# Two-layer model block: gated recurrence, differential attention and routed experts

A Trainium2 kernel in raw Bass, and a series of changes to it. Each change is traced through the code, then its result is given.

The kernel runs `DEPTH` = 2 layers over 640 tokens, and each engine has its own program with a loop over the layers. The sync engine brings weights into slots, the tensor engine multiplies and transposes into PSUM banks, and the scalar and vector engines evacuate the results and, with the gpsimd engine, transform them. Each token then goes to two of 16 experts; rows beyond 128 per expert go to as many as nine overflow blocks, which run under `If(nov > j)` with an `Else` that keeps the semaphore counts in step. Expert outputs pass through `exp_dram` and are gathered back by `posi`. Order between engines comes from counting semaphores, whose thresholds inside the layer loops grow with the layer, and order within an engine from drains and waits.

## The inputs

The reference program's inputs, by name, type and shape:

~~~text
x_prompt: float32 [1, 128, 1024]
x_sample: float32 [1, 512, 1024]
c: float32 [1, 1024]
cache_k: float32 [1, 2, 128, 4, 2, 64]
cache_v: float32 [1, 2, 128, 4, 128]
state_hgrn: float32 [1, 2, 2, 4, 64, 64]
c_ctx: float32 [1024]
w_ada: float32 [2, 1024, 6144]
b_ada: float32 [2, 6144]
w_in: float32 [2, 1024, 3584]
w_out: float32 [2, 1024, 1024]
diff_lambda: float32 [2, 4, 64]
attn_norm_g: float32 [2, 128]
mlp_ln_g: float32 [2, 256]
mlp_ln_b: float32 [2, 256]
w_spatial: float32 [2, 4, 128, 128]
b_spatial: float32 [2, 4, 128]
hgrn_lb: float32 [2, 2, 256]
hgrn_norm_g: float32 [2, 256]
ln_g: float32 [2, 2, 1024]
ln_b: float32 [2, 2, 1024]
w_router: float32 [1024, 16]
router_bias: float32 [16]
w_gate: float32 [2, 16, 1024, 512]
w_up: float32 [2, 16, 1024, 512]
w_down: float32 [2, 16, 512, 1024]
~~~

## The kernel

This version passes the check below. Parts that the changes do not touch are left out, as marked.

~~~python
import math
from contextlib import ExitStack
import concourse.bass as bass
from concourse import mybir
from concourse.alu_op_type import AluOpType as ALU
ACT = mybir.ActivationFunctionType
AXX = mybir.AxisListType.X
F32 = mybir.dt.float32
I32 = mybir.dt.int32
U8 = mybir.dt.uint8
P = 128
D = 1024
DEPTH = 2
NT = 5
T = NT * P
KD = D // P
NIN = 3584
HA = 4
DQ = 64
SCALE = DQ ** -0.5
HC = 4
LEVELS = [64, 32, 16, 8, 4, 2, 1]
NL = len(LEVELS)
GB = 4
NE = 16
DFF = 512
OVB = 9
NB = NE + OVB
NEG = 1e30
ALPHA = (2 * DEPTH) ** 0.25
EPS = 1e-5
W = 512
SLOT = KD * W
COLS = {"F": 2304, "Q": 2816, "I": 2048, "G": 3328, "UV": 1536, "VA": 1024, "KA": 512, "QA": 0}
N_PJ, N_PJA, N_PJV, N_TR = 45, 25, 20, 30
C_ID, C_TRI, C_W4, C_W16, C_E128, C_J, C_TOK, C_COS, C_SIN, C_SCAN, C_END = (
    0, 128, 384, 388, 404, 420, 429, 434, 690, 946, 1591)
def nth(l, per, n):
    return l * per + n
def loadsA(l, j, uses):
    return l * (192 if j == 2 else 176) + (128 + 16 * uses + (16 if j == 2 else 0))
def lam_init(l):
    return 0.8 - 0.6 * math.exp(-0.3 * l)
def build_program(nc, A):
    with ExitStack() as ctx:
        def sb(name, shape, dt=F32):
            return ctx.enter_context(nc.sbuf_tensor("sb_" + name, shape, dt))
        def sem(name):
            return ctx.enter_context(nc.semaphore(name))
        def dram(name, shape):
            return nc.dram_tensor(name, shape, F32, kind="Internal").ap()
# ... lines 52 to 67 left out
        psum = ctx.enter_context(nc.psum_tensor("psum", [P, 4096], F32))
        ident = cst[:, C_ID:C_ID + P]
        ar = arena
        def view(off, n, pattern=None, **kw):
            v = ar[:, off:off + n]
            return v.rearrange(pattern, **kw) if pattern else v
        HG = 5120
# ... lines 75 to 77 left out
        BW = NT * (P + 1)
# ... lines 79 to 86 left out
        AT = view(HG + 12825, 2560, "p (r h t) -> p r h t", r=2, h=2)
        AT2 = view(HG + 12825, 2560)
        S = view(HG + 15385, 1792, "p (r s e) -> p r s e", r=2, s=7)
# ... lines 90 to 119 left out
        def slotA(j):
            return wA[:, j * SLOT:(j + 1) * SLOT]
        def slotB(j):
            return ar[:, wB + j * SLOT:wB + (j + 1) * SLOT]
        def bank(i, n=512):
            return psum[:, i * 512:i * 512 + n]
# ... lines 126 to 129 left out
        def sm(n):
            o[0] += n
            return small[:, o[0] - n:o[0]]
# ... lines 133 to 153 left out
        novi = ismall[:, 36:37]
        bexi = ismall[:, 40:40 + OVB]
        R = [view(25884 + 80 * i, 80, "p (t e) -> p t e", t=NT) for i in range(12)]
        R9 = view(25884 + 960, OVB * NE, "p (j e) -> p j e", j=OVB)
        R9s = view(25884 + 960 + 144, OVB)
        lamb = view(12288, DEPTH * 4 * 64, "p (l f d) -> p l f d", l=DEPTH, f=4)
        lamp = view(13312, DEPTH * 2 * 64, "p (l f d) -> p l f d", l=DEPTH, f=2)
        x_in, consts, lam_in = sem("x_in"), sem("consts"), sem("lam_in")
        bias_in = sem("bias_in")
        cond_ready, ada_mm, ada_free = sem("cond_ready"), sem("ada_mm"), sem("ada_free")
        ada_ready, mod_out = sem("ada_ready"), sem("mod_out")
        zero_ready, zero_out = sem("zero_ready"), sem("zero_out")
        pe_setup, lb_exp, setup_done = sem("pe_setup"), sem("lb_exp"), sem("setup_done")
# ... lines 167 to 205 left out
        PRE = 2
        def until(eng, signal, n):
            eng.wait_ge(signal, n)
            eng.sem_inc(passed[eng.engine], 1)
        def in_block(l, c0, w=W):
            return bass.AP(A["w_in"].tensor, l * (D * NIN) + c0, [[NIN, P], [P * NIN, KD], [1, w]])
        def out_block(l, c0):
            return bass.AP(A["w_out"].tensor, l * (D * D) + c0, [[D, P], [P * D, KD], [1, W]])
        def gate_up(name, l, e):
            return bass.AP(A[name].tensor, (l * NE + e) * (D * DFF), [[DFF, P], [P * DFF, KD], [1, DFF]])
        def down(l, e):
            return bass.AP(A["w_down"].tensor, (l * NE + e) * (D * DFF), [[D, P], [P * D, 4], [1, D]])
        def rows(name, off, n):
            return bass.AP(A[name].tensor, off, [[0, P], [1, n]])
        def mod_rows(l, m, n):
            return bass.AP(mod_dram.tensor, l * (12 * D) + m * D, [[0, P], [6 * D, 2], [1, n * D]])
        def s3(v, k=KD):
            return v.rearrange("p (k c) -> p k c", k=k)
        block = ctx.enter_context(nc.Block())
        @block.sync
        def _(sp):
            sp.dma_start(condT[:], A["condT"]).then_inc(bias_in, 16)
            sp.dma_start(mrow, bass.AP(A["b_ada"].tensor, 0, [[0, 2], [1, DEPTH * 6 * D]])).then_inc(bias_in, 16)
            with sp.Fori(0, DEPTH) as la:
                with sp.Fori(0, 4) as i:
                    for j in range(3):
                        until(sp, ada_mm, la * 12 + i * 3 + j + 1)
                        src = bass.AP(A["w_ada"].tensor, la * (6 * D * D) + (i * (3 * W) + j * W),
                                      [[6 * D, P], [P * 6 * D, KD], [1, W]])
                        sp.dma_start(s3(slotA(j)), src).then_inc(landedA[j], 16)
            with sp.Fori(0, DEPTH) as l:
                order = ["F", "Q", "I", "UV", "VA", "KA", "QA"]
                until(sp, slots_free, l + 1)
                for b, nm in enumerate(order):
                    if b >= 3:
                        until(sp, pj_done, nth(l, N_PJ, 5 * (b - 2)))
                    dst = s3(slotA(b % 3))
                    if nm == "I":
                        sp.dma_start(dst[:, :, 0:256], in_block(l, COLS["I"], 256)).then_inc(landedA[2], 16)
                        sp.dma_start(dst[:, :, 256:512], in_block(l, COLS["G"], 256)).then_inc(landedA[2], 16)
                    else:
                        sp.dma_start(dst, in_block(l, COLS[nm])).then_inc(landedA[b % 3], 16)
                for half in range(2):
                    b = 7 + half
                    until(sp, pj_done, nth(l, N_PJ, 5 * (b - 2)))
                    sp.dma_start(s3(slotA(b % 3)), out_block(l, half * W)).then_inc(landedA[b % 3], 16)
                until(sp, pj_done, nth(l, N_PJ, N_PJ))
                with sp.Fori(0, NE // 2) as i:
                    for p in range(2):
                        slot, landed = ((slotA, landedA), (slotB, landedB))[p]
                        until(sp, gate_done, nth(l, NE, i * 2 + p + PRE - 1))
                        sp.dma_start(s3(slot(0)), gate_up("w_gate", l, i * 2 + p)).then_inc(landed[0], 16)
                        until(sp, up_done, nth(l, NE, i * 2 + p + PRE - 1))
                        sp.dma_start(s3(slot(1)), gate_up("w_up", l, i * 2 + p)).then_inc(landed[1], 16)
                        until(sp, y_done, nth(l, 2 * NE, i * 4 + 2 * p + 2))
                        sp.dma_start(s3(slot(2), 4), down(l, i * 2 + p)).then_inc(landed[2], 16)
                until(sp, y_done, nth(l, 2 * NE, 2 * NE + 2 * PRE))
                until(sp, pos_ready, l + 1)
                nov = sp.value_load(novi[0:1, :], min_val=0, max_val=OVB)
                with sp.Fori(0, OVB) as j:
                    with sp.If(nov > j):
                        until(sp, ov_pe, l * (6 * OVB) + j * 6 + 1)
                        ex = sp.value_load(bexi[0:1, bass.ds(j, 1)], min_val=0, max_val=NE - 1)
                        sp.dma_start(s3(slotA(0)), gate_up("w_gate", l, ex)).then_inc(ov_w, 16)
                        sp.dma_start(s3(slotA(1)), gate_up("w_up", l, ex)).then_inc(ov_w, 16)
                        sp.dma_start(s3(slotA(2), 4), down(l, ex)).then_inc(ov_w, 16)
                        until(sp, ov_w, l * (48 * OVB) + j * 48 + 48)
                    with sp.Else():
                        sp.sem_inc(ov_w, 48)
            until(sp, x_ready, DEPTH + 1)
            sp.dma_start(A["y"].rearrange("(t p) d -> p t d", p=P), x[:]).then_inc(out_y, 16)
            until(sp, out_y, 16)
            until(sp, out_k, 16 * DEPTH)
            until(sp, out_v, 16 * DEPTH)
            until(sp, out_s, 128 * DEPTH)
        @block.tensor
        def _(pe):
# ... lines 283 to 300 left out
            with pe.Fori(0, DEPTH) as l:
                pe.wait_ge(x_ready, l + 1)
                def tile_transposes(n, chunks):
                    for half in range(2):
                        if n > 0:
                            pe.wait_ge(tr_evac, nth(l, N_TR, 2 * n - 1 + half))
                        for q in range(4):
                            mm = pe.transpose(bank(6 + half)[:, q * P:(q + 1) * P], chunks[4 * half + q], ident)
                        mm.then_inc(tr_done, 1)
# ... lines 310 to 313 left out
                def bank_free(n):
                    if 3 <= n < N_PJA + 3:
                        pe.wait_ge(pjA, nth(l, N_PJA, n - 2))
                    elif n >= N_PJA + 3:
                        pe.wait_ge(pjV, nth(l, N_PJV, n - 2 - N_PJA))
                def landed(b):
                    pe.wait_ge(landedA[b % 3], loadsA(l, b % 3, b // 3 + 1))
# ... lines 321 to 330 left out
                def tokens_unit(b, t):
                    w, n = s3(slotA(b % 3)), 5 * b + t
                    bank_free(n)
                    for k in range(KD):
                        mm = pe.matmul(bank(n % 3), hT[:, k, t * P:(t + 1) * P], w[:, k, :],
                                       start=k == 0, stop=k == KD - 1)
                    mm.then_inc(pj_done, 1)
# ... lines 338 to 341 left out
                def U(h):
                    return psum[:, (3 + 2 * h) * 512:(3 + 2 * h) * 512 + T]
# ... lines 344 to 407 left out
                def rope_transposes(u):
                    bk = bank(7 if u % 2 else 6)
                    pe.wait_ge(r_ready, nth(l, 10, u + 1))
                    if u >= 2:
                        pe.wait_ge(r_evac, nth(l, 10, u - 1))
                    for q in range(4):
                        mm = pe.transpose(bk[:, q * P:(q + 1) * P], nat[:, u % 2, q * P:(q + 1) * P], ident)
                    mm.then_inc(r_tr, 1)
# ... lines 416 to 422 left out
                def region(n):
                    return psum[:, (n % 2) * 1536:(n % 2) * 1536 + 1280]
                def keys(t):
                    return (640, 768, [5]) if t == 0 else (0, 640, list(range(5)))
# ... lines 427 to 474 left out
                for t in range(NT):
                    pe.wait_ge(tr_evac, nth(l, N_TR, 2 * NT + 2 * t + 2))
                    for half in range(2):
# ... lines 478 to 481 left out
                        for k in range(KD):
                            mm = pe.matmul(bank(n % 3), hT[:, k, t * P:(t + 1) * P], w[:, k, :],
                                           start=k == 0, stop=k == KD - 1)
                        mm.then_inc(pj_done, 1)
                for t in range(NT):
                    pe.wait_ge(h_ready, nth(l, 2 * NT, NT + t + 1))
                    tile_transposes(2 * NT + t, [hh[:, t % 2, k * P:(k + 1) * P] for k in range(KD)])
                    pe.wait_ge(tr_evac, nth(l, N_TR, 4 * NT + 2 * t + 2))
                    for k in range(KD):
                        mm = pe.matmul(bank(3)[:, t * NE:(t + 1) * NE], hTt[:, k, :], rw[:, k, :],
# ... lines 492 to 494 left out
                M = R[0]
# ... lines 496 to 506 left out
                def gather_transposed(p, src, s0, s1):
                    for half in range(2):
                        for q in range(4):
                            k = 4 * half + q
                            mm = pe.transpose(bank(6 + half)[:, q * P:(q + 1) * P], src[:, k * P:(k + 1) * P], ident)
                        mm.then_inc(s0 if half == 0 else s1, 1)
# ... lines 513 to 554 left out
                with pe.Fori(0, OVB) as j:
                    with pe.If(nov > j):
                        pe.wait_ge(ov_g, l * (16 * OVB) + j * 16 + 16)
                        for half in range(2):
                            for q in range(4):
# ... lines 560 to 582 left out
                        pe.sem_inc(ov_pe, 6)
                pe.drain()
                pe.sem_inc(slots_free, 1)
        @block.scalar
        def _(act):
            act.dma_start(cst[:], A["cst"]).then_inc(consts, 16)
            act.dma_start(masks[:], A["masks"]).then_inc(consts, 16)
            act.dma_start(rw[:], A["w_router"].rearrange("(k p) e -> p k e", p=P)).then_inc(consts, 16)
            act.dma_start(rbias[:], rows("router_bias", 0, NE)).then_inc(consts, 16)
            act.dma_start(lbt, A["lbT"]).then_inc(consts, 16)
            act.dma_start(lamb, bass.AP(A["diff_lambda"].tensor, 0, [[0, P], [1, DEPTH * 256]])
                          .rearrange("p (l f d) -> p l f d", l=DEPTH, f=4)).then_inc(lam_in, 16)
            act.dma_start(x[:], A["x"].rearrange("(t p) d -> p t d", p=P)).then_inc(x_in, 16)
            act.wait_ge(bias_in, 32)
            act.activation(condT[:], condT[:], ACT.Silu).then_inc(cond_ready, 1)
            act.wait_ge(lbs_ready, 1)
            act.activation(lbx, lbx, ACT.Exp)
            act.activation(lams, lams, ACT.Exp).then_inc(lb_exp, 1)
            act.wait_ge(zero_ready, 2)
            act.dma_start(idt_dram.rearrange("(b r) o -> b (r o)", r=P), zrow).then_inc(zero_out, 16)
            act.dma_start(exp_dram[NE * P:, :].rearrange("(b r) d -> r b d", r=P),
                          yb[0].unsqueeze(1).to_broadcast([P, OVB, D])).then_inc(zero_out, 16)
            act.wait_ge(ada_ready, 1)
            act.dma_start(mod_dram.rearrange("l y d -> y l d"),
                          mrow.rearrange("y (l d) -> y l d", l=DEPTH)).then_inc(mod_out, 16)
            act.wait_ge(mod_out, 16)
            act.wait_ge(zero_out, 32)
            with act.Fori(0, DEPTH) as l:
                act.wait_ge(x_ready, l + 1)
                act.dma_start(ishift.rearrange("p y m d -> p y (m d)"), mod_rows(l, 0, 2)).then_inc(m01_in, 16)
                act.dma_start(gate_mod[:], mod_rows(l, 2, 1)).then_inc(m2_in, 16)
                act.dma_start(ag, rows("attn_norm_g", l * 128, 128)).then_inc(prm_in, 16)
                act.dma_start(hg, rows("hgrn_norm_g", l * 256, 256)).then_inc(prm_in, 16)
# ... lines 616 to 619 left out
                def tile_evac(n, dst):
                    for half in range(2):
                        act.wait_ge(tr_done, nth(l, N_TR, 2 * n + half + 1))
                        act.activation(dst[:, 4 * half:4 * half + 4, :],
                                       bank(6 + half).rearrange("p (k t) -> p k t", k=4), ACT.Copy).then_inc(tr_evac, 1)
                for t in range(NT):
                    tile_evac(t, hT[:, :, t * P:(t + 1) * P])
                def unit_ready(n):
                    act.wait_ge(pj_done, nth(l, N_PJ, n + 1))
                    return bank(n % 3)
                for b, dst, fn in ((0, kf, ACT.Sigmoid), (1, qf, ACT.Copy)):
                    for c in range(5):
# ... lines 632 to 634 left out
                        else:
                            a = act.activation(dst[:, :, 0:P], pb.rearrange("p (c t) -> p c t", c=4), fn)
                        a.then_inc(pjA, 1)
                plan = [(0, [10, 11, 12, 13, 14]), (2, [15, 16]), (1, [17, 18]), (3, [19])]
                for ci, (c, units) in enumerate(plan):
# ... lines 640 to 647 left out
                    for n in units:
# ... lines 649 to 652 left out
                        else:
                            a = act.activation(uv[:, t, :], pb, ACT.Gelu_apprx_tanh)
                        a.then_inc(pjA, 1)
                    for j in range(NL):
                        act.wait_ge(D_ready, nth(l, 32, 8 * ci + j + 1))
                        act.activation(Eb[:, j % 2], Eb[:, j % 2], ACT.Exp).then_inc(E_ready, 1)
                    act.wait_ge(Q_ready, nth(l, 32, 8 * ci + 6))
                    act.wait_ge(K_ready, nth(l, 32, 8 * ci + 6))
                    beta = bsum[:, c, :, 1:P + 1] if c < 2 else bsum[:, c, :, 0:P]
                    act.activation(Eb[:, 1].rearrange("p (w t) -> p w t", w=NT), beta, ACT.Exp).then_inc(E_ready, 1)
                    act.wait_ge(D_ready, nth(l, 32, 8 * ci + 8))
                    act.activation(Eb[:, 0], Eb[:, 0], ACT.Exp).then_inc(E_ready, 1)
                    act.activation(eB[:, c, :], bsum[:, c, :, P], ACT.Exp).then_inc(E_ready, 1)
                    act.wait_ge(ke_t, nth(l, 4, ci + 1))
                    act.activation(KEn.rearrange("p w d -> p (w d)"), psum[:, 1536:1536 + T], ACT.Copy).then_inc(ke_evac, 1)
                    if c >= 2:
                        act.wait_ge(s_ready, nth(l, 4, ci + 1))
                        for h in range(2):
                            for dr in range(2):
                                dst = bass.AP(A["new_s"].tensor, l * 32768 + (dr * 16384 + (c - 2 + c - 2 + h) * 4096), [[64, 64], [1, 64]])
                                act.dma_start(dst, S[64 * h:64 * h + 64, dr, (1, 0)[dr], 64 * h:64 * h + 64]).then_inc(out_s, 16)
                act.wait_ge(hg_done, l + 1)
                act.wait_ge(out_s, l * 128 + 128)
                act.dma_start(kT[:, :, 0:P], bass.AP(A["kcT"].tensor, l * 65536, [[512, P], [P, 4], [1, P]])).then_inc(kv_in, 16)
                act.dma_start(vv[:, 0, :], bass.AP(A["cache_v"].tensor, l * 65536, [[512, P], [1, 512]])).then_inc(kv_in, 16)
                for t in range(NT):
                    pb = unit_ready(20 + t)
                    act.activation(vv[:, 5 if t == 0 else t, :], pb, ACT.Copy).then_inc(pjA, 1)
                act.wait_ge(pjA, nth(l, N_PJA, 21))
                act.dma_start(bass.AP(A["new_v"].tensor, l * 65536, [[512, P], [1, 512]]), vv[:, 5, :]).then_inc(out_v, 16)
                for u in range(10):
# ... lines 684 to 694 left out
                def exps(n):
                    nk = P if n < 4 else T
                    act.wait_ge(nm_ready, nth(l, 20, n + 1))
                    for m in range(2):
                        a = act.activation(Pb[:, n % 2, m, 0:nk], psum[:, (n % 2) * 1536 + m * 640:(n % 2) * 1536 + m * 640 + nk],
                                           ACT.Exp, bias=negm[:, 2 * n + m:2 * n + m + 1], scale=SCALE,
                                           accum_out=Z[:, 2 * n + m:2 * n + m + 1])
                    a.then_inc(p_ready, 1)
                exps(0)
                for n in range(20):
# ... lines 705 to 708 left out
                    if n >= 2:
                        act.wait_ge(pv_done, nth(l, 20, n - 1))
                    act.activation(pdT[:, n % 2, 0:nk], psum[:, (n % 2) * 1536:(n % 2) * 1536 + nk], ACT.Copy).then_inc(at_evac, 1)
                act.wait_ge(mix_ready, l + 1)
                act.dma_start(lnb[:, 0, :], rows("ln_g", l * 2048, D)).then_inc(ln1_in, 16)
                act.dma_start(lnb[:, 1, :], rows("ln_b", l * 2048, D)).then_inc(ln1_in, 16)
                act.dma_start(shift2.rearrange("p y m d -> p y (m d)"), mod_rows(l, 3, 2)).then_inc(m34_in, 16)
                for t in range(NT):
                    tile_evac(NT + t, hT[:, :, t * P:(t + 1) * P])
                act.wait_ge(pjV, nth(l, N_PJV, N_PJV))
                act.dma_start(gate_mod[:], mod_rows(l, 5, 1)).then_inc(m5_in, 16)
                for t in range(NT):
                    act.wait_ge(h_ready, nth(l, 2 * NT, NT + t + 1))
# ... lines 722 to 730 left out
                with act.Fori(0, NE // 2) as i:
# ... lines 732 to 740 left out
                    act.wait_ge(yA_evac, nth(l, NE, i * 2 + 2))
                    act.dma_start(bass.AP(exp_dram.tensor, i * (2 * P * D), [[D, P], [1, D]]), yb[0]).then_inc(y_stored[0], 16)
                    for half in range(2):
                        act.wait_ge(y_done, nth(l, 2 * NE, i * 4 + 3 + half + 2 * PRE))
                        if half == 0:
                            act.wait_ge(y_stored[1], l * 128 + i * 16 + 16)
                        act.activation(yb[1][:, half * W:(half + 1) * W], bank(4 + half), ACT.Copy).then_inc(yB_evac, 1)
                    act.wait_ge(yB_evac, nth(l, NE, i * 2 + 2 + 2))
                    act.dma_start(bass.AP(exp_dram.tensor, i * (2 * P * D) + P * D, [[D, P], [1, D]]), yb[1]).then_inc(y_stored[1], 16)
                until(act, y_stored[0], l * 128 + 144)
                until(act, pos_ready, l + 1)
                nov = act.value_load(novi[0:1, :], min_val=0, max_val=OVB)
                with act.Fori(0, OVB) as j:
                    with act.If(nov > j):
                        act.wait_ge(ov_pe, l * (6 * OVB) + j * 6 + 2)
                        act.activation(xgT[0], psum[:, 3072:4096].rearrange("p (k t) -> p k t", k=KD), ACT.Copy).then_inc(ov_act, 1)
                        act.wait_ge(ov_pe, l * (6 * OVB) + j * 6 + 3)
                        act.activation(sg[0], bank(0), ACT.Silu).then_inc(ov_act, 1)
                        act.wait_ge(ov_pe, l * (6 * OVB) + j * 6 + 5)
                        act.activation(aT[0], bank(6).rearrange("p (k t) -> p k t", k=4), ACT.Copy).then_inc(ov_act, 1)
                        act.wait_ge(ov_pe, l * (6 * OVB) + j * 6 + 7)
                        act.activation(yb[0], psum[:, 2048:3072], ACT.Copy).then_inc(ov_act, 1)
                        act.wait_ge(ov_act, l * (4 * OVB) + j * 4 + 4)
                        act.dma_start(bass.AP(exp_dram.tensor, j * (P * D) + NE * P * D, [[D, P], [1, D]]), yb[0]).then_inc(ov_st, 16)
                        until(act, ov_st, l * (16 * OVB) + j * 16 + 16)
                    with act.Else():
                        act.drain()
                        act.sem_inc(ov_act, 4)
                        act.sem_inc(ov_st, 16)
        @block.gpsimd
        def _(gp):
            gp.memset(mhalf, -0.5)
            gp.memset(zrow, 0.0).then_inc(zero_ready, 1)
            gp.memset(yb[0], 0.0).then_inc(zero_ready, 1)
            with gp.Fori(0, DEPTH) as l:
                until(gp, x_ready, l + 1)
                def inv_sqrt(n, dst, src):
                    until(gp, var_ready, nth(l, 5, n))
                    gp.tensor_scalar(dst, src, EPS, None, ALU.add)
                    gp.drain()
                    gp.tensor_tensor(dst, dst, mhalf[:, 0:dst.shape[1]], ALU.pow).then_inc(rstd_ready, 1)
                order = [0, 2, 1, 3]
                for ci, c in enumerate(order):
                    if ci % 2 == 0:
                        if ci:
                            until(gp, o_mm, nth(l, 4, 2))
                        else:
                            until(gp, tr_done, nth(l, N_TR, 10))
                        gp.memset(AT2, 0.0).then_inc(at_zero, 1)
                    until(gp, k_ready, nth(l, 4, ci + 1))
                    for j in range(1, NL + 1):
                        until(gp, E_ready, nth(l, 40, 10 * ci + j))
                        if ci or j > 1:
                            until(gp, lv_mm, nth(l, 64, 16 * ci + 2 * j - 2))
                        gp.tensor_tensor(Kb[:, j % 2], kf[:, c], Eb[:, (j - 1) % 2], ALU.mult).then_inc(K_ready, 1)
                    until(gp, E_ready, nth(l, 40, 10 * ci + (9 if c < 2 else 8)))
                    until(gp, K_ready, nth(l, 32, 8 * ci + 7))
                    gp.tensor_tensor(kf[:, c], kf[:, c], Eb[:, 0 if c < 2 else 1], ALU.mult).then_inc(K_ready, 1)
                inv_sqrt(1, rstd, mv[:, :, 1])
                inv_sqrt(2, rs, ms)
                inv_sqrt(3, rs, ms)
                inv_sqrt(4, rstd, mv[:, :, 1])
                until(gp, pos_ready, l + 1)
                for t in range(NT):
                    for q in range(2):
                        gp.indirect_dma_start(idt_dram, bass.IndirectOffsetOnAxis(ap=posi[:, t, q:q + 1], axis=0),
                                              cst[:, C_TOK + t:C_TOK + t + 1], None).then_inc(id_scat, 16)
                until(gp, id_scat, l * 160 + 160)
                until(gp, h_stored[0], l * 48 + 48)
                until(gp, h_stored[1], l * 32 + 32)
                gp.dma_start(idrow, idt_dram.rearrange("(b r) o -> b (r o)", r=P)).then_inc(id_row, 16)
                until(gp, ids_ready, l + 1)
                with gp.Fori(0, NE // 2) as i:
# ... lines 814 to 821 left out
                with gp.Fori(0, OVB) as j:
                    with gp.If(nov > j):
                        until(gp, ov_pe, l * (6 * OVB) + j * 6 + 1)
                        gp.tensor_copy(ismall[:, 62:63], ismall[:, bass.ds(j + (10 + NE), 1)])
                        gp.drain()
                        gp.indirect_dma_start(xg[0], None, tok_dram,
                                              bass.IndirectOffsetOnAxis(ap=ismall[:, 62:63], axis=0)).then_inc(ov_g, 16)
                    with gp.Else():
                        gp.dma_start(spare[0:1, bass.ds(j, 1)], idt_dram[0:1, :]).then_inc(ov_g, 16)
                    until(gp, ov_g, l * (16 * OVB) + j * 16 + 16)
                until(gp, y_stored[0], l * 128 + 144)
                until(gp, y_stored[1], l * 128 + 144)
                until(gp, ov_st, l * (16 * OVB) + 16 * OVB)
                for t in range(NT):
                    if t >= 2:
                        until(gp, cmb_used, nth(l, NT, t - 1))
                    for q, dst in enumerate((xg[t % 2], yb[t % 2])):
                        gp.indirect_dma_start(dst, None, exp_dram,
                                              bass.IndirectOffsetOnAxis(ap=posi[:, t, q:q + 1], axis=0)).then_inc(cmb_in[t % 2], 16)
                inv_sqrt(5, rstd, mv[:, :, 1])
        @block.vector
        def _(v):
            dr_ = v.drain
            def tt(out, a, b, op=ALU.mult):
                return v.tensor_tensor(out, a, b, op)
            def ts(out, a, s1, s2=None, op0=ALU.mult, op1=ALU.add):
                return v.tensor_scalar(out, a, s1, s2, op0) if s2 is None else v.tensor_scalar(out, a, s1, s2, op0, op1)
            def stt(out, a, s, b, op0, op1):
                return v.scalar_tensor_tensor(out, a, s, b, op0, op1)
            v.wait_ge(consts, 80)
            v.wait_ge(lam_in, 16)
            v.tensor_copy(lbm, lbt[:, 0, :])
            for l_ in range(1, DEPTH):
                dr_()
                tt(lbm, lbm, lbt[:, l_, :], ALU.max)
            dr_()
            tt(lbx, lbt, lbm.unsqueeze(1).to_broadcast([P, DEPTH, 4]), ALU.subtract)
            tt(lamp[:, :, 0, :], lamb[:, :, 0, :], lamb[:, :, 1, :])
# ... lines 860 to 896 left out
            with v.Fori(0, DEPTH) as l:
# ... lines 898 to 905 left out
                def modulated(dst, t, m):
                    y = 0 if t == 0 else 1
                    stt(dst, m[:, y, 1, :], 1.0, x[:, t, :], ALU.add, ALU.mult)
                    dr_()
                    return tt(dst, dst, m[:, y, 0, :], ALU.add)
                v.wait_ge(m01_in, l * 16 + 16)
                for t in range(NT):
                    if t >= 2:
                        v.wait_ge(tr_done, nth(l, N_TR, 2 * (t - 1)))
                    modulated(hin[:, t % 2, :], t, ishift).then_inc(h_ready, 1)
                dr_()
                v.wait_ge(tr_done, nth(l, N_TR, 10))
                v.memset(gpad[:, :, 0:1], 0.0)
                v.wait_ge(prm_in, nth(l, 96, 96))
                ts(ag, ag, oml_l)
                order = [0, 2, 1, 3]
                def w5(ap):
                    return ap.rearrange("p (w t) -> p w t", w=NT)
                def distance(c, j, dst):
                    m = LEVELS[j]
                    nb = P // (2 * m)
                    b0 = 1 if c < 2 else 0
                    beta = bsum[:, c, :, b0:b0 + P].rearrange("p w (b u m) -> p w b u m", b=nb, u=2)
                    out = dst.rearrange("p (w b u m) -> p w b u m", w=NT, b=nb, u=2)
                    mid = bsum[:, c, :, 1:P + 1].rearrange("p w (b u m) -> p w b u m", b=nb, u=2)[:, :, :, 0, m - 1:m]
                    midb = mid.to_broadcast([P, NT, nb, m])
                    tt(out[:, :, :, 1, :], beta[:, :, :, 1, :], midb, ALU.subtract)
                    return tt(out[:, :, :, 0, :], midb, beta[:, :, :, 0, :], ALU.subtract)
                for ci, c in enumerate(order):
                    pair, dr = c % 2, c // 2
                    if ci == 0:
                        v.wait_ge(pjA, nth(l, N_PJA, 5))
                    if ci % 2 == 0:
                        if ci:
                            until(v, o_mm, nth(l, 4, 2))
                            until(v, out_s, l * 128 + 64)
                        dr_()
                        v.memset(S2, 0.0)
                        dr_()
                        v.sem_inc(s_zero, 1)
                    dr_()
                    ts(gpad[:, :, 1:P + 1], w5(kf[:, c]), omlb[:, c:c + 1], lb[:, c:c + 1]).then_inc(f_ready, 1)
                    dr_()
                    ts(kf[:, c], kf[:, c], nomlb[:, c:c + 1], omlb[:, c:c + 1]).then_inc(k_ready, 1)
                    v.wait_ge(g_ready, nth(l, 4, ci + 1))
                    v.tensor_tensor_scan(bsum2[:, c], cst[:, C_SCAN:C_SCAN + BW], gpad2, 0.0, ALU.mult, ALU.add)
                    dr_()
                    if ci:
                        v.wait_ge(K_ready, nth(l, 32, 8 * ci))
                    distance(c, 0, Eb[:, 0]).then_inc(D_ready, 1)
                    distance(c, 1, Eb[:, 1]).then_inc(D_ready, 1)
                    if ci % 2 == 0:
                        v.wait_ge(at_zero, nth(l, 2, ci // 2 + 1))
                    def take(j):
                        mk = masks[:, 0 if j == 0 else dr * NL + j, :].unsqueeze(1).to_broadcast([P, NT, P])
                        for h in range(2):
                            dr_()
                            until(v, lv_mm, nth(l, 64, 16 * ci + 2 * j + h + 1))
                            v.copy_predicated(w5(AT[:, dr, h, :]), mk,
                                              w5(psum[:, (3 + 2 * h) * 512:(3 + 2 * h) * 512 + T])).then_inc(lv_acc, 1)
                    if ci == 0:
                        v.wait_ge(pjA, nth(l, N_PJA, 10))
                    for j in range(1, NL + 1):
                        v.wait_ge(E_ready, nth(l, 40, 10 * ci + j))
                        if ci or j > 1:
                            v.wait_ge(lv_mm, nth(l, 64, 16 * ci + 2 * j - 2))
                        tt(Qb[:, j % 2], qf[:, c], Eb[:, (j - 1) % 2]).then_inc(Q_ready, 1)
                        take(j - 1)
                        if j + 1 < NL:
                            dr_()
                            v.wait_ge(K_ready, nth(l, 32, 8 * ci + j))
                            distance(c, j + 1, Eb[:, (j + 1) % 2]).then_inc(D_ready, 1)
                    take(NL)
                    dr_()
                    v.wait_ge(K_ready, nth(l, 32, 8 * ci + 7))
                    b0 = 1 if c < 2 else 0
                    tt(w5(Eb[:, 0]), bsum[:, c, :, P:P + 1].to_broadcast([P, NT, P]), bsum[:, c, :, b0:b0 + P],
                       ALU.subtract).then_inc(D_ready, 1)
                    v.wait_ge(E_ready, nth(l, 40, 10 * ci + (8 if c < 2 else 9)))
                    tt(qf[:, c], qf[:, c], Eb[:, 1 if c < 2 else 0]).then_inc(Q_ready, 1)
                    v.wait_ge(E_ready, nth(l, 40, 10 * ci + 10))
                    v.wait_ge(ds_mm, nth(l, 4, ci + 1))
                    if ci % 2 == 0:
# ... lines 989 to 996 left out
                    if dr == 1:
                        for h in range(2):
                            v.wait_ge(o_mm, nth(l, 4, 2 * pair + h + 1))
                            c0 = (3 + 2 * h) * 512
                            v.tensor_copy(oc[:, :, (2 * pair + h) * 64:(2 * pair + h) * 64 + 64],
                                          w5(psum[:, c0:c0 + T])[:, :, 64 * h:64 * h + 64]).then_inc(o_evac, 1)
                v.wait_ge(pjA, nth(l, N_PJA, 20))
                vv_ = uv[:, :, 256:512]
                for t in range(NT):
# ... lines 1006 to 1016 left out
                dr_()
                tt(vv_, vv_, mb.unsqueeze(1).to_broadcast([P, NT, 256]), ALU.add).then_inc(v_ready, 1)
                sq = view(HG + 8345, 1280, "p (t c) -> p t c", t=NT)
                sq4 = view(HG + 8345, 1280, "p (t h e) -> p (t h) e", t=NT, h=HC)
# ... lines 1021 to 1041 left out
                v.sem_inc(hg_done, 1)
                v.wait_ge(out_s, l * 128 + 128)
                for u in range(10):
                    t = u % 5
# ... lines 1046 to 1048 left out
                    if u == 2:
                        v.wait_ge(out_k, l * 16 + 16)
                    v.wait_ge(pj_done, nth(l, N_PJ, n + 1))
                    pb = bank(n % 3)
                    dst = nat[:, u % 2, :]
# ... lines 1054 to 1081 left out
                for n in range(20):
# ... lines 1083 to 1091 left out
                        v.wait_ge(at_tr, nth(l, 20, n - 1))
                    stt(pd[:, n % 2, 0:nk], Pb[:, n % 2, 1, 0:nk], cc[:, n:n + 1], Pb[:, n % 2, 0, 0:nk],
                        ALU.mult, ALU.add).then_inc(pd_ready, 1)
                    t = n // 4 - 1
                    if n % 4 == 1 and t >= 0 or n == 19:
                        for t in ([t] if n < 19 else [4]):
                            until(v, pv_done, nth(l, 20, 4 * t + 4))
                            rz0 = rZ[:, 8 * t:8 * t + 8].rearrange("p (h m) -> p h m", h=HA)[:, :, 0:1]
                            dr_()
                            tt(oa[:, t, :].rearrange("p (h e) -> p h e", h=HA),
                               bank(6 + t % 2).rearrange("p (h e) -> p h e", h=HA),
                               rz0.to_broadcast([P, HA, P])).then_inc(oa_evac, 1)
                dr_()
                sqa = view(HG + 13824, 2560, "p (t c) -> p t c", t=NT)
# ... lines 1106 to 1115 left out
                dr_()
                tt(oa4, oa4, ag.unsqueeze(1).to_broadcast([P, 20, P])).then_inc(mix_ready, 1)
                def layer_norm(n, landed, each):
                    dr_()
# ... lines 1120 to 1127 left out
                        dr_()
                        tt(x[:, t, :], x[:, t, :], lnb[:, 0, :])
                        dr_()
                        tt(x[:, t, :], x[:, t, :], lnb[:, 1, :], ALU.add)
                        dr_()
                        each(t)
                v.wait_ge(m2_in, l * 16 + 16)
                for t in range(NT):
                    y = 0 if t == 0 else 1
                    for half in range(2):
                        n = 35 + 2 * t + half
                        cs = slice(half * W, (half + 1) * W)
                        dr_()
                        v.wait_ge(pj_done, nth(l, N_PJ, n + 1))
                        tt(x1t[half], bank(n % 3), gate_mod[:, y, cs]).then_inc(pjV, 1)
                        dr_()
                        stt(x[:, t, cs], x[:, t, cs], ALPHA, x1t[half], ALU.mult, ALU.add)
                        dr_()
                        v.bn_stats(stats[:, t, half, :], x[:, t, cs])
                v.wait_ge(m34_in, l * 16 + 16)
                def moe_input(t):
                    if t >= 2:
                        v.wait_ge(tr_done, nth(l, N_TR, 4 * NT + 2 * (t - 1)))
                        v.wait_ge(h_stored[t % 2], (l * 48 if t % 2 == 0 else l * 32) + 16 * (t // 2))
                    modulated(hh[:, t % 2, :], t, shift2).then_inc(h_ready, 1)
                layer_norm(4, ln1_in, moe_input)
# ... lines 1154 to 1157 left out
                def over(v1, n=NE):
                    return v1.unsqueeze(1).to_broadcast([P, NT, n])
                def each_of(vt, n=NE):
                    return vt.to_broadcast([P, NT, n])
# ... lines 1162 to 1165 left out
                def col(i):
                    return s4[:, :, i]
                def f(i):
                    return g4[i].rearrange("p t g -> p (t g)")
# ... lines 1170 to 1262 left out
                with v.Fori(0, NE // 2) as i:
# ... lines 1264 to 1270 left out
                    for half in range(2):
                        v.wait_ge(y_done, nth(l, 2 * NE, i * 4 + 1 + half + 2 * PRE))
                        if half == 0:
                            v.wait_ge(y_stored[0], l * 128 + i * 16 + 16)
                        v.tensor_copy(yb[0][:, half * W:(half + 1) * W], bank(4 + half)).then_inc(yA_evac, 1)
                dr_()
                nov = v.value_load(novi[0:1, :], min_val=0, max_val=OVB)
                with v.Fori(0, OVB) as j:
                    with v.If(nov > j):
                        v.wait_ge(ov_pe, l * (6 * OVB) + j * 6 + 4)
                        v.wait_ge(ov_act, l * (4 * OVB) + j * 4 + 2)
                        tt(av[0], sg[0], bank(1)).then_inc(ov_dve, 1)
                    with v.Else():
                        v.drain()
                        v.sem_inc(ov_dve, 1)
                v.wait_ge(m5_in, l * 16 + 16)
                for t in range(NT):
                    y = 0 if t == 0 else 1
                    a, b = xg[t % 2], yb[t % 2]
                    dr_()
                    v.wait_ge(cmb_in[t % 2], (l * 96 if t % 2 == 0 else l * 64) + 32 * (t // 2 + 1))
                    ts(a, a, wt[:, t, 0:1])
                    dr_()
                    stt(a, b, wt[:, t, 1:2], a, ALU.mult, ALU.add)
                    dr_()
                    tt(a, a, gate_mod[:, y, :])
                    dr_()
                    stt(x[:, t, :], x[:, t, :], ALPHA, a, ALU.mult, ALU.add).then_inc(cmb_used, 1)
                    dr_()
                    for half in range(2):
# ... lines 1301 to 1303 left out
def shape_constants(np):
# ... lines 1305 to 1320 left out
        sin[:, o:o + 16], sin[:, o + 16:o + 32] = -np.sin(ang), np.sin(ang)
    c[:, C_COS:C_COS + 256] = cos.reshape(4, P, 64).transpose(1, 0, 2).reshape(P, 256)
    c[:, C_SIN:C_SIN + 256] = sin.reshape(4, P, 64).transpose(1, 0, 2).reshape(P, 256)
    scan = np.ones((NT, P + 1), np.float32)
    scan[:, 0] = 0
    c[:, C_SCAN:C_END] = scan.reshape(1, -1)
    m = np.zeros((P, 2 * NL + 1, P), np.uint8)
    s, t = np.arange(P)[:, None], np.arange(P)[None]
    m[:, 0] = s == t
    for j, h in enumerate(LEVELS):
        same = s // (2 * h) == t // (2 * h)
        su, tu = (s // h) % 2, (t // h) % 2
        m[:, 1 + j] = same & (su == 0) & (tu == 1)
        m[:, 1 + NL + j] = same & (su == 1) & (tu == 0)
    return c, m
def kernel(**inputs):
# ... lines 1337 to 1361 left out
    A = {}
    for name in arrays:
        arrays[name] = np.ascontiguousarray(arrays[name])
        A[name] = nc.dram_tensor(name, list(arrays[name].shape), mb.dt.from_np(arrays[name].dtype), kind="ExternalInput").ap()
    for name, shape in outs.items():
        A[name] = nc.dram_tensor(name, list(shape), mb.dt.float32, kind="ExternalOutput").ap()
# ... lines 1368 to 1374 left out
~~~

## The check

Each version is built for the chip and then run in the instruction-level simulator with its race detector on. The run must end, and the outputs must be finite and agree with the reference within bounds. A version can fail by a data race (a PSUM bank conflict among them), a semaphore race, a deadlock, NaN or inf, wrong values, a read of memory that it has not written, or a refusal by the build. The simulator fills memory that was never written with NaN and refuses most reads of bytes that still belong to an earlier tile.

## Change 1, to the kernel above

~~~diff
--- before.py
+++ after.py
@@ -598,15 +598,13 @@
             act.wait_ge(lbs_ready, 1)
             act.activation(lbx, lbx, ACT.Exp)
             act.activation(lams, lams, ACT.Exp).then_inc(lb_exp, 1)
-            act.wait_ge(zero_ready, 2)
+            act.wait_ge(zero_ready, 1)
             act.dma_start(idt_dram.rearrange("(b r) o -> b (r o)", r=P), zrow).then_inc(zero_out, 16)
-            act.dma_start(exp_dram[NE * P:, :].rearrange("(b r) d -> r b d", r=P),
-                          yb[0].unsqueeze(1).to_broadcast([P, OVB, D])).then_inc(zero_out, 16)
             act.wait_ge(ada_ready, 1)
             act.dma_start(mod_dram.rearrange("l y d -> y l d"),
                           mrow.rearrange("y (l d) -> y l d", l=DEPTH)).then_inc(mod_out, 16)
             act.wait_ge(mod_out, 16)
-            act.wait_ge(zero_out, 32)
+            act.wait_ge(zero_out, 16)
             with act.Fori(0, DEPTH) as l:
                 act.wait_ge(x_ready, l + 1)
                 act.dma_start(ishift.rearrange("p y m d -> p y (m d)"), mod_rows(l, 0, 2)).then_inc(m01_in, 16)
@@ -764,14 +762,12 @@
                         act.dma_start(bass.AP(exp_dram.tensor, j * (P * D) + NE * P * D, [[D, P], [1, D]]), yb[0]).then_inc(ov_st, 16)
                         until(act, ov_st, l * (16 * OVB) + j * 16 + 16)
                     with act.Else():
-                        act.drain()
                         act.sem_inc(ov_act, 4)
                         act.sem_inc(ov_st, 16)
         @block.gpsimd
         def _(gp):
             gp.memset(mhalf, -0.5)
             gp.memset(zrow, 0.0).then_inc(zero_ready, 1)
-            gp.memset(yb[0], 0.0).then_inc(zero_ready, 1)
             with gp.Fori(0, DEPTH) as l:
                 until(gp, x_ready, l + 1)
                 def inv_sqrt(n, dst, src):
@@ -913,8 +909,8 @@
                     if t >= 2:
                         v.wait_ge(tr_done, nth(l, N_TR, 2 * (t - 1)))
                     modulated(hin[:, t % 2, :], t, ishift).then_inc(h_ready, 1)
-                dr_()
                 v.wait_ge(tr_done, nth(l, N_TR, 10))
+                dr_()
                 v.memset(gpad[:, :, 0:1], 0.0)
                 v.wait_ge(prm_in, nth(l, 96, 96))
                 ts(ag, ag, oml_l)
@@ -937,8 +933,8 @@
                         v.wait_ge(pjA, nth(l, N_PJA, 5))
                     if ci % 2 == 0:
                         if ci:
-                            until(v, o_mm, nth(l, 4, 2))
-                            until(v, out_s, l * 128 + 64)
+                            v.wait_ge(o_mm, nth(l, 4, 2))
+                            v.wait_ge(out_s, l * 128 + 64)
                         dr_()
                         v.memset(S2, 0.0)
                         dr_()
@@ -959,8 +955,8 @@
                     def take(j):
                         mk = masks[:, 0 if j == 0 else dr * NL + j, :].unsqueeze(1).to_broadcast([P, NT, P])
                         for h in range(2):
+                            v.wait_ge(lv_mm, nth(l, 64, 16 * ci + 2 * j + h + 1))
                             dr_()
-                            until(v, lv_mm, nth(l, 64, 16 * ci + 2 * j + h + 1))
                             v.copy_predicated(w5(AT[:, dr, h, :]), mk,
                                               w5(psum[:, (3 + 2 * h) * 512:(3 + 2 * h) * 512 + T])).then_inc(lv_acc, 1)
                     if ci == 0:
@@ -972,8 +968,8 @@
                         tt(Qb[:, j % 2], qf[:, c], Eb[:, (j - 1) % 2]).then_inc(Q_ready, 1)
                         take(j - 1)
                         if j + 1 < NL:
+                            v.wait_ge(K_ready, nth(l, 32, 8 * ci + j))
                             dr_()
-                            v.wait_ge(K_ready, nth(l, 32, 8 * ci + j))
                             distance(c, j + 1, Eb[:, (j + 1) % 2]).then_inc(D_ready, 1)
                     take(NL)
                     dr_()
@@ -1095,7 +1091,7 @@
                     t = n // 4 - 1
                     if n % 4 == 1 and t >= 0 or n == 19:
                         for t in ([t] if n < 19 else [4]):
-                            until(v, pv_done, nth(l, 20, 4 * t + 4))
+                            v.wait_ge(pv_done, nth(l, 20, 4 * t + 4))
                             rz0 = rZ[:, 8 * t:8 * t + 8].rearrange("p (h m) -> p h m", h=HA)[:, :, 0:1]
                             dr_()
                             tt(oa[:, t, :].rearrange("p (h e) -> p h e", h=HA),
@@ -1137,8 +1133,8 @@
                     for half in range(2):
                         n = 35 + 2 * t + half
                         cs = slice(half * W, (half + 1) * W)
+                        v.wait_ge(pj_done, nth(l, N_PJ, n + 1))
                         dr_()
-                        v.wait_ge(pj_done, nth(l, N_PJ, n + 1))
                         tt(x1t[half], bank(n % 3), gate_mod[:, y, cs]).then_inc(pjV, 1)
                         dr_()
                         stt(x[:, t, cs], x[:, t, cs], ALPHA, x1t[half], ALU.mult, ALU.add)
@@ -1281,14 +1277,13 @@
                         v.wait_ge(ov_act, l * (4 * OVB) + j * 4 + 2)
                         tt(av[0], sg[0], bank(1)).then_inc(ov_dve, 1)
                     with v.Else():
-                        v.drain()
                         v.sem_inc(ov_dve, 1)
                 v.wait_ge(m5_in, l * 16 + 16)
                 for t in range(NT):
                     y = 0 if t == 0 else 1
                     a, b = xg[t % 2], yb[t % 2]
-                    dr_()
                     v.wait_ge(cmb_in[t % 2], (l * 96 if t % 2 == 0 else l * 64) + 32 * (t // 2 + 1))
+                    dr_()
                     ts(a, a, wt[:, t, 0:1])
                     dr_()
                     stt(a, b, wt[:, t, 1:2], a, ALU.mult, ALU.add)
~~~

The change drops the zero fill of the last `exp_dram` rows, removes the drains from the `Else` branches of the scalar and vector engines, reorders several vector waits and drains, and turns some `until` calls into `wait_ge`. Two things are to be checked: whether every `exp_dram` row that the final gathers read has been stored, and whether `ov_dve` reaches each count only after the matching write of `av[0]`.

The final gathers read `exp_dram` at `posi[:, t, q:q + 1]`, the index at which token ids were scattered. The scalar engine stores the 16 main blocks in eight trips of two, and overflow block j by the store that signals `ov_st`. There are 2 × 640 = 1280 entries. An expert with k overflow blocks holds more than 128k of them, so ten blocks cannot occur and `OVB` = 9 drops none. Zeros stayed only in blocks past `nov`, where no expert output belongs, so this place holds.

`ov_dve` gains one per trip. On a taken trip the increment hangs on `tt(av[0], sg[0], bank(1))` and fires at its completion. The first untaken trip now runs `v.sem_inc(ov_dve, 1)` with no drain or wait in between.

The Trainium skill's page "PSUM — Partial Sum Buffer" says that a sequencer instruction waits only until earlier ones are dispatched. Within a layer, the `Else` of trip nov can therefore supply count nov while the product of trip nov - 1 is in flight. A wait for that count by the reader of `av[0]`, which stands in lines left out, can then pass before `av[0]` is written, which is a semaphore race.

Verdict: it fails with a semaphore race.

Result: the version failed with a semaphore race.

~~~text
SemaphoreRace: PE (I-2698) waits for semaphore $205 ov_dve >= 2, which can be met by DVE (I-6034) (incremented it to 2) and also by DVE (I-6036) (incremented it to 3): on hardware the wait may pass after either.
~~~

## Change 2, to the kernel above

~~~diff
--- before.py
+++ after.py
@@ -598,15 +598,13 @@
             act.wait_ge(lbs_ready, 1)
             act.activation(lbx, lbx, ACT.Exp)
             act.activation(lams, lams, ACT.Exp).then_inc(lb_exp, 1)
-            act.wait_ge(zero_ready, 2)
+            act.wait_ge(zero_ready, 1)
             act.dma_start(idt_dram.rearrange("(b r) o -> b (r o)", r=P), zrow).then_inc(zero_out, 16)
-            act.dma_start(exp_dram[NE * P:, :].rearrange("(b r) d -> r b d", r=P),
-                          yb[0].unsqueeze(1).to_broadcast([P, OVB, D])).then_inc(zero_out, 16)
             act.wait_ge(ada_ready, 1)
             act.dma_start(mod_dram.rearrange("l y d -> y l d"),
                           mrow.rearrange("y (l d) -> y l d", l=DEPTH)).then_inc(mod_out, 16)
             act.wait_ge(mod_out, 16)
-            act.wait_ge(zero_out, 32)
+            act.wait_ge(zero_out, 16)
             with act.Fori(0, DEPTH) as l:
                 act.wait_ge(x_ready, l + 1)
                 act.dma_start(ishift.rearrange("p y m d -> p y (m d)"), mod_rows(l, 0, 2)).then_inc(m01_in, 16)
@@ -771,7 +769,6 @@
         def _(gp):
             gp.memset(mhalf, -0.5)
             gp.memset(zrow, 0.0).then_inc(zero_ready, 1)
-            gp.memset(yb[0], 0.0).then_inc(zero_ready, 1)
             with gp.Fori(0, DEPTH) as l:
                 until(gp, x_ready, l + 1)
                 def inv_sqrt(n, dst, src):
@@ -937,8 +934,8 @@
                         v.wait_ge(pjA, nth(l, N_PJA, 5))
                     if ci % 2 == 0:
                         if ci:
-                            until(v, o_mm, nth(l, 4, 2))
-                            until(v, out_s, l * 128 + 64)
+                            v.wait_ge(o_mm, nth(l, 4, 2))
+                            v.wait_ge(out_s, l * 128 + 64)
                         dr_()
                         v.memset(S2, 0.0)
                         dr_()
@@ -959,8 +956,8 @@
                     def take(j):
                         mk = masks[:, 0 if j == 0 else dr * NL + j, :].unsqueeze(1).to_broadcast([P, NT, P])
                         for h in range(2):
+                            v.wait_ge(lv_mm, nth(l, 64, 16 * ci + 2 * j + h + 1))
                             dr_()
-                            until(v, lv_mm, nth(l, 64, 16 * ci + 2 * j + h + 1))
                             v.copy_predicated(w5(AT[:, dr, h, :]), mk,
                                               w5(psum[:, (3 + 2 * h) * 512:(3 + 2 * h) * 512 + T])).then_inc(lv_acc, 1)
                     if ci == 0:
@@ -972,8 +969,8 @@
                         tt(Qb[:, j % 2], qf[:, c], Eb[:, (j - 1) % 2]).then_inc(Q_ready, 1)
                         take(j - 1)
                         if j + 1 < NL:
+                            v.wait_ge(K_ready, nth(l, 32, 8 * ci + j))
                             dr_()
-                            v.wait_ge(K_ready, nth(l, 32, 8 * ci + j))
                             distance(c, j + 1, Eb[:, (j + 1) % 2]).then_inc(D_ready, 1)
                     take(NL)
                     dr_()
@@ -1095,7 +1092,7 @@
                     t = n // 4 - 1
                     if n % 4 == 1 and t >= 0 or n == 19:
                         for t in ([t] if n < 19 else [4]):
-                            until(v, pv_done, nth(l, 20, 4 * t + 4))
+                            v.wait_ge(pv_done, nth(l, 20, 4 * t + 4))
                             rz0 = rZ[:, 8 * t:8 * t + 8].rearrange("p (h m) -> p h m", h=HA)[:, :, 0:1]
                             dr_()
                             tt(oa[:, t, :].rearrange("p (h e) -> p h e", h=HA),
~~~

The change removes the memset of `yb[0]` and the zero fill of the last `exp_dram` rows, lowers the `zero_ready` and `zero_out` counts, turns some vector `until` calls into `wait_ge`, and moves two waits ahead of their drains. Two things are to be checked: whether every `exp_dram` row gathered through `posi` has been stored, and whether `copy_predicated` in `take` runs only after its `lv_mm` count.

The final gathers take rows of `exp_dram` at `posi`, the index that also placed the token ids. Rows 0 to 2047 are the 16 main blocks, stored by eight trips of two; gpsimd waits for both `y_stored` counts before it gathers. Overflow block j is stored whole when `nov > j`, and gpsimd waits for all 9 × 16 of `ov_st`. With 1280 entries, ten overflow blocks would need more than 10 × 128, so nine suffice. The zeros survived only in blocks past `nov`, which carry no expert output; a token combined from there would have lost a term. Removing them leaves every gathered row stored. The counts agree too: one memset gives `zero_ready` 1, and one DMA gives `zero_out` 16.

Each chunk of `take` covers eight levels with two halves, so 16 counts of `lv_mm` per chunk and 64 per layer. The wait for `16 * ci + 2 * j + h + 1` now stands ahead of `dr_()`, and `v.copy_predicated` follows both in the vector program. The matmul is awaited, and the drain still separates the copy from earlier vector writes of `AT`.

Verdict: it passes the check.

Result: the version passed the check.

## Change 3, on top of change 2

~~~diff
--- before.py
+++ after.py
@@ -746,7 +746,6 @@
                     act.wait_ge(yB_evac, nth(l, NE, i * 2 + 2 + 2))
                     act.dma_start(bass.AP(exp_dram.tensor, i * (2 * P * D) + P * D, [[D, P], [1, D]]), yb[1]).then_inc(y_stored[1], 16)
                 until(act, y_stored[0], l * 128 + 144)
-                until(act, pos_ready, l + 1)
                 nov = act.value_load(novi[0:1, :], min_val=0, max_val=OVB)
                 with act.Fori(0, OVB) as j:
                     with act.If(nov > j):
@@ -762,7 +761,6 @@
                         act.dma_start(bass.AP(exp_dram.tensor, j * (P * D) + NE * P * D, [[D, P], [1, D]]), yb[0]).then_inc(ov_st, 16)
                         until(act, ov_st, l * (16 * OVB) + j * 16 + 16)
                     with act.Else():
-                        act.drain()
                         act.sem_inc(ov_act, 4)
                         act.sem_inc(ov_st, 16)
         @block.gpsimd
@@ -956,8 +954,8 @@
                     def take(j):
                         mk = masks[:, 0 if j == 0 else dr * NL + j, :].unsqueeze(1).to_broadcast([P, NT, P])
                         for h in range(2):
+                            dr_()
                             v.wait_ge(lv_mm, nth(l, 64, 16 * ci + 2 * j + h + 1))
-                            dr_()
                             v.copy_predicated(w5(AT[:, dr, h, :]), mk,
                                               w5(psum[:, (3 + 2 * h) * 512:(3 + 2 * h) * 512 + T])).then_inc(lv_acc, 1)
                     if ci == 0:
@@ -969,8 +967,8 @@
                         tt(Qb[:, j % 2], qf[:, c], Eb[:, (j - 1) % 2]).then_inc(Q_ready, 1)
                         take(j - 1)
                         if j + 1 < NL:
+                            dr_()
                             v.wait_ge(K_ready, nth(l, 32, 8 * ci + j))
-                            dr_()
                             distance(c, j + 1, Eb[:, (j + 1) % 2]).then_inc(D_ready, 1)
                     take(NL)
                     dr_()
~~~

The change removes the scalar engine's `pos_ready` wait before it loads `novi` and its drain in the `Else` branch, and puts two vector drains back ahead of the `lv_mm` and `K_ready` waits. Two things are to be checked: whether the scalar engine's load of `novi` is ordered after the current layer's write of it, and whether `ov_act` reaches each count only after the matching activation completes.

The sync engine loads `novi` behind `until(sp, pos_ready, l + 1)`, so that count stands for a written `novi`. gpsimd passes the same count before it scatters ids through `posi`, and it enters its expert loop only after `ids_ready`. The expert outputs come from the tokens those ids name; the vector engine copies those of the first expert of each pair into `yb[0]` and signals `yA_evac`. The scalar engine waits for `yA_evac` in each of its eight trips, then stores, and `y_stored[0]` at `l * 128 + 144` requires all eight stores of this layer. The load of `novi` behind that wait follows the layer's write.

A taken trip raises `ov_act` by four activations, and the body itself runs `act.wait_ge(ov_act, l * (4 * OVB) + j * 4 + 4)`, then waits for `ov_st`. When a later `Else` runs `act.sem_inc(ov_act, 4)`, no counted activation or store is in flight, so each count keeps its meaning without the drain.

In `take` and before `distance`, `dr_()` followed by the wait still puts both ahead of the vector instruction.

Verdict: it passes the check.

Result: the version passed the check.

## Change 4, on top of change 3

~~~diff
--- before.py
+++ after.py
@@ -745,7 +745,7 @@
                         act.activation(yb[1][:, half * W:(half + 1) * W], bank(4 + half), ACT.Copy).then_inc(yB_evac, 1)
                     act.wait_ge(yB_evac, nth(l, NE, i * 2 + 2 + 2))
                     act.dma_start(bass.AP(exp_dram.tensor, i * (2 * P * D) + P * D, [[D, P], [1, D]]), yb[1]).then_inc(y_stored[1], 16)
-                until(act, y_stored[0], l * 128 + 144)
+                act.wait_ge(y_stored[0], l * 128 + 144)
                 nov = act.value_load(novi[0:1, :], min_val=0, max_val=OVB)
                 with act.Fori(0, OVB) as j:
                     with act.If(nov > j):
@@ -759,7 +759,7 @@
                         act.activation(yb[0], psum[:, 2048:3072], ACT.Copy).then_inc(ov_act, 1)
                         act.wait_ge(ov_act, l * (4 * OVB) + j * 4 + 4)
                         act.dma_start(bass.AP(exp_dram.tensor, j * (P * D) + NE * P * D, [[D, P], [1, D]]), yb[0]).then_inc(ov_st, 16)
-                        until(act, ov_st, l * (16 * OVB) + j * 16 + 16)
+                        act.wait_ge(ov_st, l * (16 * OVB) + j * 16 + 16)
                     with act.Else():
                         act.sem_inc(ov_act, 4)
                         act.sem_inc(ov_st, 16)
@@ -768,9 +768,9 @@
             gp.memset(mhalf, -0.5)
             gp.memset(zrow, 0.0).then_inc(zero_ready, 1)
             with gp.Fori(0, DEPTH) as l:
-                until(gp, x_ready, l + 1)
+                gp.wait_ge(x_ready, l + 1)
                 def inv_sqrt(n, dst, src):
-                    until(gp, var_ready, nth(l, 5, n))
+                    gp.wait_ge(var_ready, nth(l, 5, n))
                     gp.tensor_scalar(dst, src, EPS, None, ALU.add)
                     gp.drain()
                     gp.tensor_tensor(dst, dst, mhalf[:, 0:dst.shape[1]], ALU.pow).then_inc(rstd_ready, 1)
@@ -778,24 +778,23 @@
                 for ci, c in enumerate(order):
                     if ci % 2 == 0:
                         if ci:
-                            until(gp, o_mm, nth(l, 4, 2))
+                            gp.wait_ge(o_mm, nth(l, 4, 2))
                         else:
-                            until(gp, tr_done, nth(l, N_TR, 10))
+                            gp.wait_ge(tr_done, nth(l, N_TR, 10))
                         gp.memset(AT2, 0.0).then_inc(at_zero, 1)
-                    until(gp, k_ready, nth(l, 4, ci + 1))
+                    gp.wait_ge(k_ready, nth(l, 4, ci + 1))
                     for j in range(1, NL + 1):
-                        until(gp, E_ready, nth(l, 40, 10 * ci + j))
-                        if ci or j > 1:
-                            until(gp, lv_mm, nth(l, 64, 16 * ci + 2 * j - 2))
+                        gp.wait_ge(E_ready, nth(l, 40, 10 * ci + j))
+                        gp.wait_ge(lv_mm, nth(l, 64, 16 * ci + 2 * j - 2)) if ci or j > 1 else None
                         gp.tensor_tensor(Kb[:, j % 2], kf[:, c], Eb[:, (j - 1) % 2], ALU.mult).then_inc(K_ready, 1)
-                    until(gp, E_ready, nth(l, 40, 10 * ci + (9 if c < 2 else 8)))
-                    until(gp, K_ready, nth(l, 32, 8 * ci + 7))
+                    gp.wait_ge(E_ready, nth(l, 40, 10 * ci + (9 if c < 2 else 8)))
+                    gp.wait_ge(K_ready, nth(l, 32, 8 * ci + 7))
                     gp.tensor_tensor(kf[:, c], kf[:, c], Eb[:, 0 if c < 2 else 1], ALU.mult).then_inc(K_ready, 1)
                 inv_sqrt(1, rstd, mv[:, :, 1])
                 inv_sqrt(2, rs, ms)
                 inv_sqrt(3, rs, ms)
                 inv_sqrt(4, rstd, mv[:, :, 1])
-                until(gp, pos_ready, l + 1)
+                gp.wait_ge(pos_ready, l + 1)
                 for t in range(NT):
                     for q in range(2):
                         gp.indirect_dma_start(idt_dram, bass.IndirectOffsetOnAxis(ap=posi[:, t, q:q + 1], axis=0),
~~~

The change replaces `until` by `wait_ge` in the scalar engine's overflow code and in the gpsimd code up to `pos_ready`, dropping the `passed` increments there. Two things are to be checked: whether the `ov_st` wait ending the `If` body completes before the next iteration rewrites `yb[0]` or increments `ov_st`, and whether each gpsimd write of `Kb` is held by both `E_ready` and `lv_mm`.

In a taken trip one DMA from `yb[0]` adds 16 to `ov_st`, and `act.wait_ge(ov_st, l * (16 * OVB) + j * 16 + 16)` closes the body. Earlier trips account for exactly `l * 144 + j * 16`, so the threshold needs all 16 of this store. The Trainium skill's page "DMA: Bandwidth & Descriptors" says that only the full 16 means all data landed. The next rewrite of `yb[0]`, and the `Else` line `act.sem_inc(ov_st, 16)`, lie behind that wait; dropping the increment of `passed`, on which no printed line waits, moves neither.

For `Kb`, the scalar engine raises `E_ready` ten times per chunk, seven in the level loop and three after it, so `10 * ci + j` marks the `Eb[:, (j - 1) % 2]` being read. The `lv_mm` wait is now a Python conditional expression, evaluated while the program is built: it is still emitted whenever `ci or j > 1`. Its threshold `16 * ci + 2 * j - 2` covers levels 0 to j - 2, and from j = 3 on level j - 2 is the previous user of `Kb[:, j % 2]`; for j = 1 and 2 any previous user in the layer is in the chunk before, whose 16 counts the threshold includes. Both waits precede the `gp.tensor_tensor` that writes the slot, except at j = 1 of the first chunk, where the layer has no earlier user and only `E_ready` is awaited.

Verdict: it passes the check.

Result: the version passed the check.
